# A change to a kernel

A Trainium2 kernel in raw Bass. Each change is traced through the code before it is run; then its result is given, and at the end why.

## The inputs

From the reference program:

~~~python
D_MODEL = 1024
BATCH = 1
SEQ = 1024
DEPTH = 1
DEC_BATCH = 8
DEC_SEQ = 16
PAST_LEN = 512
CHUNK = 64
Q_BLOCK = 128
MIX_DIM = D_MODEL
SSD_WIDTH = MIX_DIM // 2
SSD_HEADDIM = 64
SSD_HEADS = SSD_WIDTH // SSD_HEADDIM
SSD_GROUPS = 2
SSD_HPG = SSD_HEADS // SSD_GROUPS
SSD_STATE = 128
SSD_CONV = 4
SSD_CHUNK = CHUNK
SSD_CONV_DIM = SSD_WIDTH + 2 * SSD_GROUPS * SSD_STATE
DA_WIDTH = MIX_DIM - SSD_WIDTH
DA_DK = 64
DA_DV = 2 * DA_DK
DA_HEADS = DA_WIDTH // DA_DV
REL_BUCKETS = 32
REL_MAX_DIST = 128
D_FF = ((8 * D_MODEL // 3 + 127) // 128) * 128
FFN_CONV = 3
EPS = 1e-6
IN_DIM = SSD_WIDTH + SSD_CONV_DIM + SSD_HEADS + 3 * DA_WIDTH
SPLITS = [SSD_WIDTH,
          SSD_WIDTH + SSD_CONV_DIM,
          SSD_WIDTH + SSD_CONV_DIM + SSD_HEADS,
          SSD_WIDTH + SSD_CONV_DIM + SSD_HEADS + DA_WIDTH,
          SSD_WIDTH + SSD_CONV_DIM + SSD_HEADS + 2 * DA_WIDTH]
kernel_name = 'hybrid_ssd_diffattn_streaming_encoder_step'
~~~

The reference program's inputs, by name, type and shape:

~~~text
x_prompt: float32 [1, 1024, 1024]
x_sample: float32 [8, 16, 1024]
c_prompt: float32 [1, 1024]
c_sample: float32 [8, 1024]
cache_k: float32 [1, 8, 512, 4, 128]
cache_v: float32 [1, 8, 512, 4, 128]
state_ssm: float32 [1, 8, 8, 64, 128]
state_ssm_conv: float32 [1, 8, 3, 1024]
state_ffn_conv: float32 [1, 8, 2, 5632]
w_ada: float32 [1, 1024, 6144]
b_ada: float32 [1, 6144]
norm_mix_w: float32 [1, 1024]
w_in: float32 [1, 1024, 3080]
ssm_conv_w: float32 [1, 4, 1024]
ssm_conv_b: float32 [1, 1024]
ssm_dt_bias: float32 [1, 8]
ssm_a_log: float32 [1, 8]
ssm_d: float32 [1, 8]
ssm_norm_w: float32 [1, 512]
lambda_q1: float32 [1, 64]
lambda_k1: float32 [1, 64]
lambda_q2: float32 [1, 64]
lambda_k2: float32 [1, 64]
attn_subln_w: float32 [1, 128]
rel_bias: float32 [32, 4]
w_out: float32 [1, 1024, 1024]
norm_ffn_w: float32 [1, 1024]
w_up: float32 [1, 1024, 5632]
ffn_conv_w: float32 [1, 3, 5632]
ffn_conv_b: float32 [1, 5632]
w_down: float32 [1, 2816, 1024]
final_norm_w: float32 [1024]
~~~

## The kernel

This version passes the check below. Parts that the changes do not touch are left out, as marked.

~~~python
from contextlib import ExitStack
import numpy as np
import concourse.bass as bass
from concourse import mybir
F32 = mybir.dt.float32
F32R = mybir.dt.float32r
ALU = mybir.AluOpType
ACT = mybir.ActivationFunctionType
AX = mybir.AxisListType
P = 128
D = 1024
KT = D // P
SEQ, NB, TS, PAST = 1024, 8, 16, 512
T = SEQ + NB * TS
NT = T // P
NPT = SEQ // P
HS, HP, HN = 8, 64, 128
NH, DK, DV = 4, 64, 128
# ... lines 19 to 25 left out
TG = 384
NG = T // TG
XB_W = 3 + SEQ + NB * (TS + 3)
def constants():
# ... lines 30 to 57 left out
    at, cols = 0, {}
    for k, v in c.items():
        cols[k] = (at, at + v.shape[1])
        at += v.shape[1]
    return np.concatenate([np.asarray(v, np.float32) for v in c.values()], 1), cols, onehot[0:32].astype(np.float32)
def build(nc, a, o):
# ... lines 64 to 71 left out
    x2_d = dram("x2_scratch", (T, D))
# ... lines 73 to 75 left out
    def at(name, shape, off, dt=F32):
        n = int(np.prod(shape[1:])) * 4
        assert off + n <= top, (name, off + n - top)
        return nc.alloc_sbuf_tensor_at(name, shape, dt, offset=off)
    def keep(name, shape, dt=F32):
        off = cursor[0]
        cursor[0] = off + (int(np.prod(shape[1:])) * 4 + 31) // 32 * 32
        return at(name, shape, off, dt)
    class Region:
        def __init__(self, off, end):
            self.off, self.end = off, end
        def __call__(self, name, shape, dt=F32):
# ... lines 88 to 90 left out
            return at(name, shape, off, dt)
    CONST = keep("CONST", [P, NCONST])
    def C(name, rows=P, c0=0, c1=None):
        lo, hi = ccols[name]
        return CONST[0:rows, lo + c0:(hi if c1 is None else lo + c1)]
# ... lines 96 to 98 left out
    XSQ = [at(f"x_squares_unread{i}", [P, D], cursor[0] - (i + 1) * D * 4) for i in range(2)]
# ... lines 100 to 113 left out
    SSY = keep("y_squares", [P, 2 * NT])
    HB = keep("head_vectors", [P, 4, HS])
    DT = keep("dt", [P, NT, HS])
    DTA = keep("dt_a", [P, NT, HS])
    dtt_off = cursor[0]
    DTT = keep("dt_tmp", [P, 2, NT, HS])
    sm_off = cursor[0]
    SM = keep("decay_logs", [P, 176])
    L1 = at("row_sum_1", [P, NH * NPT], sm_off)
    EL = at("eps_of_rows", [P, NH * NPT + 1], sm_off + 4 * NH * NPT)
    ESM = keep("decays", [P, 176])
    KEEP_END = cursor[0]
    R1 = cursor[0]
    R2 = R1 + 2 * KT * T * 4
    R3 = R2 + KT * T * 4
    R4 = R3 + 4 * T * 4
    r = Region(xr_off, xr_off + 8192)
    CROW = r("cond_rows", [NCOND, D])
    CROWS = r("cond_silu", [NCOND, D])
    r = Region(R4, R4 + 2 * (XB_W + T) * 4)
# ... lines 134 to 140 left out
    r = Region(R1, R2)
    HH = r("h_hi", [P, KT, T], F32R)
    HL = r("h_lo", [P, KT, T], F32R)
    HALF = KT // 2 * T * 4
    WA = [at(f"w_ada{i}", [P, KT, 512], R1 + off) for i, off in enumerate((2 * HALF, 0, HALF, 3 * HALF))]
    XIN = at("x_T", [P, NT, KT, P], R2)
    XBC = at("xbc_T", [P, 8, T], R2)
    ZT = at("z_T", [P, 4, T], R3)
# ... lines 149 to 151 left out
    GR = at("gate_rows", [NCOND, 2, D], xr_off)
    r = Region(R4, top)
    XRAW = r("conv_in", [P, 2, XB_W])
    CACC = r("conv_acc", [P, 2, T])
# ... lines 156 to 158 left out
    DTROW = r("dt_by_heads", [HS, T])
    CT = r("cond_T", [P, KT, 32])
    BVEC = r("bias_by_distance", [NH, 384])
    TAILR = at("ssm_tail_rows", [27, D], xr_off)
# ... lines 163 to 172 left out
    CD = at("ssd_chunk_decay", [P, NPT, HS], dtt_off)
# ... lines 174 to 178 left out
    QT = r("q_T", [P, NH, T])
    KTT = r("k_T", [P, NH, T])
    r = Region(R4, top)
    VTOK = r("v_rows", [P, NT, 512])
    tmpa_off = r.off
    TMPA = r("kv_tmp_a", [P, T])
    BH = at("bias_hi", [P, NH, 256], tmpa_off, F32R)
    BL = at("bias_lo", [P, NH, 256], xr_off + 4096, F32R)
    BIASS = at("bias_sample", [P, 144], tmpa_off + 4096)
    TMPB = at("kv_tmp_b", [P, T], xr_off)
    brev_off = tmpa_off + 4096 + 576
    BREV3 = at("bias_flipped_a", [P, 3, 256], brev_off)
    BREV1 = at("bias_flipped_b", [P, 256], xr_off + 4608)
    BREVS = at("bias_flipped_sample", [P, 144], xr_off + 4608 + 1024)
    r = Region(R1, R2)
# ... lines 194 to 198 left out
    VC = [r("v_cache_a", [P, 4, 512]), at("v_cache_b", [P, 4, 512], R2)]
    OT = r("o_T", [P, NH, T])
    ATB = [r("attn_T_a", [P, D])]
    IDR = r("ident_r", [P, P], F32R)
    BIASP = at("bias_prompt", [P, NH, 256], R1)
    ATB.append(at("attn_T_b", [P, D], xr_off))
    KTS = at("k_cache_T", [P, 2, NH, 512], R1)
# ... lines 206 to 209 left out
    OB = r("o_rows_s", [P, P])
    r = Region(xr_off, xr_off + 8192)
    PX = r("probs_new", [P, NB, P])
    r = Region(xr_off + 4096, xr_off + 8192)
    QBD = r("q_blocks", [P, NH, NB, 32])
# ... lines 215 to 222 stand in the diff
    XA = r("x_new", [P, 3, D])
    GMS = r("gate_sample", [P, D])
    XT_ = r("x_tmp", [P, 2, 512])
    GMP = r("gate_prompt", [P, D])
    XM = [[XR[:, 0, :], XR[:, 1, :], X0C[:, :]]] + [[XA[:, jj, :] for jj in range(3)]] * 2
    FROW = at("ffn_conv_rows", [20, 2 * DFF], R4)
# ... lines 229 to 244 left out
    SQJ = at("squares_unread", [P, D], ff - 4 * TG * 4)
# ... lines 246 to 256 left out
    N2R = [[at(f"h2_raw{i}", [P, KT, P], off)
# ... lines 258 to 268 left out
    FROWS = at("ffn_tail_rows", [18, 2 * DFF], h2b)
    ctx = ExitStack()
    with ctx:
        PS = ctx.enter_context(nc.psum_tensor("PS", [P, 8, 512], F32))
        sems = {}
        def sem(name):
            if name not in sems:
                sems[name] = ctx.enter_context(nc.semaphore(name))
            return sems[name]
        count = {}
        def step(e, ins, name):
            count[name] = count.get(name, 0) + 1
            ins.then_inc(sem(name), 1)
            e.wait_ge(sem(name), count[name])
        def mark(ins, name):
            count[name] = count.get(name, 0) + 1
            ins.then_inc(sem(name), 1)
# ... lines 286 to 292 stand in the diff
            return sem(of), ONCE[of].index(name) + 1
        def again(e, name):
            e.wait_ge(sem(name), count[name])
        PHASES = ["ssd", "proj_qkv", "attn_prompt", "attn_sample", "ffn"]
# ... lines 297 to 318 left out
        IN_ORDER = [(n, g) for g in range(NG) for n in range(2)] + [(n, g) for n in range(2, 24) for g in range(NG)]
        def in_done(n):
            return max(q for q, (m, _) in enumerate(IN_ORDER) if m == n) + 1
        def unit_used(n):
            if n < N_OUT0:
                return sem("proj"), in_done(n)
            if n < N_FFN0:
                return sem("out_used"), n - N_OUT0 + 1
# ... lines 327 to 332 left out
        def cols_unit(w, c0):
            return w[0, :, c0:c0 + P].rearrange("(k p) n -> p k n", p=P)
# ... lines 335 to 338 left out
        for c0 in IN_COLS:
            units.append(cols_unit(a["w_in"], c0))
        N_OUT0 = len(units)
# ... lines 342 to 367 left out
        MOD_ACT = [[(g, k) for g in range(NG) for k in HALVES[0]],
# ... lines 369 to 372 left out
        MOD_LO = [[i for i, (g, _) in enumerate(sum(MOD_DVE, [])) if g == group][-1] + 1 for group in range(NG)]
        MOD_LO[2] += 1
        SUMMED = [MIXED.index(("d", 0, FT - 1)), MIXED.index(("d", 0, 2 * FT - 1))]
        SQUARES_AT = {SUMMED[gg] + 2 + jj: (gg, jj) for gg in range(2) for jj in range(3)}
# ... lines 377 to 382 stand in the diff
        def score_bank(i, m):
            return 2 * m if i >= 4 else 4 + m
        PIECES = [sum(1 + (TILE_ORDER[u % NPT] >= 4) for u in range(t)) for t in range(NH * NPT + 1)]
        @block.sync
        def _(sp):
# ... lines 388 to 412 left out
            def pair_in(i):
                if i >= 2:
                    sp.wait_ge(sem("ada_used"), 4 + i - 1)
                c0 = LATE_SECTIONS[i // 4] * D
                for t in range(2):
                    k = 2 * (i % 4) + t
                    sp.dma_start(UA[2 * (i % 2) + t][:, :], a["w_ada"][0, k * P:(k + 1) * P, c0:c0 + D])\
# ... lines 420 to 434 left out
        def _(pe):
            ident = C("ident")
            def turn(out, src, rows=P):
                return pe.transpose(out, src, C("ident", rows, 0, rows))
            pe.wait_ge(sem("cond_in"), 48)
            pe.wait_ge(*once("cond_silu"))
# ... lines 441 to 459 left out
            def ada_sum(c):
# ... lines 461 to 463 left out
                for k in range(4):
                    mm = pe.matmul(PS[:, 6 + c % 2, k * NCOND:(k + 1) * NCOND], MR[:, c % 2, k * P:(k + 1) * P],
                                   C("cond_sum"), start=True, stop=True)
# ... lines 467 to 476 left out
            for j in range(NT):
                x_turn(j)
                if j == 5:
                    pe.wait_ge(*once("cond_T"))
# ... lines 481 to 483 left out
            pe.wait_ge(sem("xT_dve"), NT)
            pe.wait_ge(sem("xT_act"), NT)
# ... lines 486 to 518 left out
            def late_sum(s):
                pe.wait_ge(sem("ada_row"), 4 + s + 1)
                pe.wait_ge(sem("ada_sum_out"), 4 + s)
                if s < 2:
                    for half in range(2):
                        mm = pe.matmul(PS[0:NCOND, 4 + half, :], C(f"cond_sum{half}"), MRL[:, :], start=True, stop=True)
                else:
                    for k in range(KT):
                        mm = pe.matmul(PS[:, 6, k * NCOND:(k + 1) * NCOND], MRL[:, (k % 4) * P:(k % 4 + 1) * P],
                                       C(f"cond_sum{k // 4}"), start=True, stop=True)
# ... lines 529 to 567 left out
            pe.wait_ge(*once("dt_by_heads"))
# ... lines 569 to 576 left out
            pe.wait_ge(*once("dta"))
# ... lines 578 to 586 left out
            def ssd_in(j):
                cols = slice(j * P, (j + 1) * P)
# ... lines 589 to 592 left out
                else:
                    pe.wait_ge(sem("proj_out"), 36)
                    pe.wait_ge(sem("xbc_silu"), 8)
                    pe.wait_ge(*once("tail_rows"))
                    pe.wait_ge(*once("sums_out"))
# ... lines 598 to 614 left out
            def ssd_out(j):
                cols = slice(j * P, (j + 1) * P)
# ... lines 617 to 642 left out
            pe.wait_ge(*once("state_rows"))
            ssd_in(NPT)
            def h0_turn(pr):
                pe.wait_ge(sem(f"h0_in{pr}"), 16)
                if pr == 0:
                    pe.wait_ge(sem("ssd_m"), NT)
                    pe.wait_ge(sem("z_rows"), NT)
# ... lines 650 to 655 left out
            for pr in range(4):
# ... lines 657 to 666 left out
                if pr == 0:
                    pe.wait_ge(sem("xde"), NT)
                    pe.wait_ge(sem("seg_exp"), NT)
# ... lines 670 to 682 left out
            pe.wait_ge(sem("bc_rows"), NT)
            pe.wait_ge(sem("h_new"), 4)
            def kv_turn(i):
# ... lines 686 to 689 left out
                for j in range(NT):
                    mm = turn(PS[:, 4 + j // 3, (j % 3) * P:(j % 3 + 1) * P], src[:, j * P:(j + 1) * P])
                mm.then_inc(sem("kv_turned"), 1)
            def yn_turn(j):
# ... lines 694 to 696 left out
                for k in range(4):
                    mm = turn(PS[:, 3 + 4 * (j % 2), k * P:(k + 1) * P], ZT[:, k, j * P:(j + 1) * P])
# ... lines 699 to 709 left out
            for h in range(NH):
                pe.matmul(PS[:, 6 + h // 2, (h % 2) * 256:(h % 2 + 1) * 256], C("flip"),
                          BREV3[:, h, :] if h < 3 else BREV1[:, :], start=True, stop=True)
            pe.matmul(PS[:, 5, 0:144], C("flip16"), BREVS[:, :], start=True, stop=True)\
# ... lines 714 to 716 left out
            def scores(s):
                h, i = blocks[s]
                W = (i + 1) * P
# ... lines 720 to 723 left out
                for c0 in range(0, W, 512):
                    c1 = min(W, c0 + 512)
                    for m in range(2):
                        pe.matmul(PS[:, S[m] + c0 // 512, 0:c1 - c0], QT[m * DK:(m + 1) * DK, h, i * P:(i + 1) * P],
                                  KTT[m * DK:(m + 1) * DK, h, c0:c1], start=True, stop=c1 <= lo)
                if s == 0:
                    pe.wait_ge(*once("bias_ready"))
# ... lines 731 to 745 left out
            def attn_values(t):
# ... lines 747 to 750 left out
                for k in range(i + 1):
                    mm = pe.matmul(PS[:, 7, 0:P], VTOK[:, k, h * DV:(h + 1) * DV],
# ... lines 753 to 793 left out
            pe.wait_ge(*once("q_blocks"))
# ... lines 795 to 811 left out
            pe.wait_ge(sem("attn_s"), NB)
            turn(PS[:, 6, 320:448], OB[:, :]).then_inc(sem("attn_s_T"), 1)
            phase_end(pe, "attn_sample")
            def o_sum(i):
# ... lines 816 to 839 stand in the diff
                                pe.wait_ge(sem("mix_out"), 6 * (g - 1) + 2 * jj + half + 1)
                            lhs = slice((3 * g + jj) * P, (3 * g + jj + 1) * P)
                            ws = slice(half * 512, (half + 1) * 512)
                            out = PS[:, 2 * jj + half, :]
                            pe.matmul(out, YH[:, f, lhs], WH[n % 3][:, ws], start=(f == 0), stop=False)
                            pe.matmul(out, YH[:, f, lhs], WL[n % 3][:, ws], start=False, stop=False)
                            mm = pe.matmul(out, YL[:, f, lhs], WH[n % 3][:, ws], start=False, stop=(f == KT - 1))
                            if f == KT - 1 and 2 * jj + half < 5:
# ... lines 848 to 854 stand in the diff
                                      FROW[:, c * P:(c + 1) * P], 20)
                        mm.then_inc(sem("pe_once"), 1)
                    if g == 2 and f in OUT_NORM_AT:
                        turn_tile(OUT_NORM_AT.index(f))
# ... lines 859 to 886 left out
            for s, (kind, grp, i) in enumerate(MIXED):
                n = N_MIXED + s
                weights_ready(pe, n)
                if kind == "u":
                    if i == 0:
                        pe.wait_ge(sem("h_lo"), NT)
# ... lines 893 to 896 left out
                gg, f = divmod(i, FT)
# ... lines 898 to 901 left out
                for jj in range(3):
                    for half in range(2):
                        if f == 0 and gg >= 1:
                            pe.wait_ge(sem("down_out"), 6 * (gg - 1) + 2 * jj + half + 1)
                        lhs = slice(jj * P, (jj + 1) * P)
                        ws = slice(half * 512, (half + 1) * 512)
# ... lines 908 to 928 left out
        def _(ve):
# ... lines 930 to 934 left out
            ve.wait_ge(*once("cond_turned"))
# ... lines 936 to 944 left out
            def setup_cols():
# ... lines 946 to 950 left out
                ve.wait_ge(*once("setup_turned"))
# ... lines 952 to 973 left out
            def modulate(blocks):
                for g, k in blocks:
                    n = 3 if g < 2 else 2
                    cols = slice(g * TG, g * TG + n * P)
                    x = XIN[:, 3 * g:3 * g + n, k, :]
                    hi = HH[:, k, cols].bitcast(F32).rearrange("p (j n) -> p j n", j=n)
                    lo = HL[:, k, cols].rearrange("p (j n) -> p j n", j=n)
                    ve.wait_ge(sem("mod_hi"), MOD_HI[g, k])
                    if g == 2:
                        mark(ve.tensor_tensor(lo, x, hi, ALU.subtract), "mod_lo")
                        continue
                    ch(ve.scalar_tensor_tensor(out=x, in0=x, scalar=AM[:, k, 0:1], in1=hi, op0=ALU.mult, op1=ALU.subtract))
# ... lines 986 to 994 left out
            for j in range(6, NT):
# ... lines 996 to 1087 left out
            ve.wait_ge(*once("dt_raw"))
            out(ve.tensor_copy(DTROW[:, :].rearrange("p (g n) -> p g n", g=NG), PS[0:HS, 4:7, 0:TG]), "dve_once")
            ve.wait_ge(*once("dt_turned"))
# ... lines 1091 to 1095 left out
            ve.wait_ge(*once("dt_ln"))
# ... lines 1097 to 1107 left out
            ve.wait_ge(*once("sums"))
            out(ve.tensor_copy(SM[:, :], PS[:, 7, 0:176]), "dve_once")
            ve.wait_ge(*once("tails_turned"))
            ve.wait_ge(sem("gates_out"), 32)
            out(ve.tensor_copy(TAILR[:, :].rearrange("p (a n) -> p a n", a=2), PS[0:27, 4:6, :]), "dve_once")
            ve.wait_ge(*once("decays"))
# ... lines 1114 to 1134 left out
            def ssd_tile_out(j):
# ... lines 1136 to 1155 left out
                out(ve.tensor_tensor(ZT[:, :, j * P:(j + 1) * P], YX[:, :].rearrange("p (k n) -> p k n", k=4),
                                     ZT[:, :, j * P:(j + 1) * P], ALU.mult), "ssd_y")
# ... lines 1158 to 1164 left out
            ve.wait_ge(*once("state_turned"))
# ... lines 1166 to 1173 left out
            for pr in range(4):
                if pr % 2 == 0:
                    if pr:
                        ve.wait_ge(sem("h_add"), pr)
                    out(ve.tensor_tensor(SEG[:, 1, :, :], BC2[0][:, pr // 2, :].unsqueeze(1).to_broadcast([P, NB, P]),
                                         C("inblk").unsqueeze(2).to_broadcast([P, NB, P]), ALU.mult), "b_blocks")
# ... lines 1180 to 1187 left out
                again(ve, "dve_step")
                out(ve.tensor_tensor(H0[pr], H0[pr], PS[:, 3:5, :].rearrange("p b n -> p (b n)"), ALU.add), "h_new")
            ve.wait_ge(sem("ssd_out"), NT)
            ve.wait_ge(*once("yo_rows"))
# ... lines 1192 to 1194 left out
            def y_rows(j):
                for g in range(2):
                    y = ZT[:, 2 * g:2 * g + 2, j * P:(j + 1) * P]
                    mark(ve.tensor_scalar(y, y, SSY[:, 2 * j + g:2 * j + g + 1], None, ALU.mult),
                         "dve_step" if g == 0 else "yn")
            def y_cols(j):
                ve.wait_ge(sem("yn_turned"), j + 1)
                mark(ve.tensor_tensor(ZT[:, :, j * P:(j + 1) * P], PS[:, 3 + 4 * (j % 2), :].rearrange("p (k n) -> p k n", k=4),
                                      VCOL[:, 16:20].unsqueeze(2).to_broadcast([P, 4, P]), ALU.mult), "y_cols")
            ve.wait_ge(*once("ssy_sd"))
            ch(ve.reciprocal(SSY[:, :], SSY[:, :]))
            y_rows(0)
            for j in range(NT):
                if j + 1 < NT:
# ... lines 1209 to 1225 left out
            ve.wait_ge(*once("bias_turned"))
            mark(ve.tensor_copy(BIASP[:, 0:2, :], PS[:, 6, :].rearrange("p (h n) -> p h n", h=2)), "dve_step")
            mark(ve.tensor_copy(IDR[:, :], C("ident")), "dve_step")
            mark(ve.tensor_copy(BIASS[:, :], PS[:, 5, 0:144]), "dve_step")
            ch(ve.tensor_copy(BIASP[:, 2:4, :], PS[:, 7, :].rearrange("p (h n) -> p h n", h=2)))
            ch(ve.tensor_tensor(BIASP[:, :, P:2 * P], BIASP[:, :, P:2 * P],
                                C("future").unsqueeze(1).to_broadcast([P, NH, P]), ALU.add))
            ch(ve.tensor_copy(BH[:, :, :], BIASP[:, :, :]))
            out(ve.tensor_tensor(BL[:, :, :], BIASP[:, :, :], BH[:, :, :].bitcast(F32), ALU.subtract), "dve_once")
# ... lines 1235 to 1248 left out
            for s in range(NBK + 1):
                if s < NBK:
                    h, i = blocks[s]
                    W = (i + 1) * P
                    for m in range(2):
# ... lines 1254 to 1256 left out
                        c0 = 512 * score_bank(i, m)
                        mark(ve.tensor_reduce(MX[:, 2 * (s % 2) + m:2 * (s % 2) + m + 1], PSF[:, c0:c0 + W], AX.X,
# ... lines 1259 to 1263 left out
            ch(ve.tensor_scalar(EL[:, 0:NH * NPT], EL[:, 0:NH * NPT], -1.0, DV * EPS, ALU.add, ALU.mult))
# ... lines 1265 to 1268 left out
            for m in range(2):
                for h in range(NH):
                    ins = ve.tensor_copy(QBD[m * DK:(m + 1) * DK, h, :, m * TS:(m + 1) * TS],
                                         QT[m * DK:(m + 1) * DK, h, SEQ:T].rearrange("p (b t) -> p b t", b=NB))
                    if (m, h) != (1, NH - 1):
                        mark(ins, "dve_step")
            again(ve, "dve_step")
# ... lines 1276 to 1282 left out
            def weights(b):
# ... lines 1284 to 1289 left out
                out(ve.tensor_scalar(CSEL[:, b % 2, :], C("pick"), RL[:, 0:1], None, ALU.mult), "combine")
# ... lines 1291 to 1294 left out
            for b in range(NB):
# ... lines 1296 to 1301 left out
                out(ve.tensor_reduce(MX[:, b % 2:b % 2 + 1], S, AX.X, ALU.max, negate=True), "row_max_s")
                if b + 1 < NB:
                    keys_out(b + 1)
                weights(b)
                if b >= 1:
# ... lines 1307 to 1343 stand in the diff
                    x = X[b // 2][:, (b % 2) * 512:(b % 2 + 1) * 512]
                    mark(ve.tensor_tensor(x, x, tmp[:, b % 2, :], ALU.add), added)
                for b in range(6):
                    bank_done(b)
                    if b >= 2:
                        again(ve, added)
                    mark(ve.tensor_tensor(tmp[:, b % 2, :], PS[:, b, :], gates[b // 2][:, (b % 2) * 512:(b % 2 + 1) * 512],
                                          ALU.mult), read)
                    if b >= 1:
# ... lines 1353 to 1360 stand in the diff
                    else:
                        ve.wait_ge(sem("out_used"), (g + 1) * KT)
                    ve.wait_ge(sem(f"rows_in{b // 2}"), 16 * (g + 1))
                if g == 2:
                    first_six_normed()
                gate_and_add(mix_done, [GMS if 3 * g + jj == NPT else GMP for jj in range(3)], XM[g], XT_, "mix_out", "x_new")
                if g == 1:
                    ve.wait_ge(*once("ffn_turned"))
# ... lines 1369 to 1388 left out
            def conv(grp, buf, dst, c, bias):
                LP, n = (NA, NA) if grp == 0 else (256, TG)
                for t in range(3 - grp):
                    w = FFNC[:, c, t:t + 1]
                    for part, src in enumerate(parts(grp, buf, t)):
                        d = dst[:, 0:LP] if part == 0 else dst[:, LP:n].rearrange("p (b t) -> p b t", b=NB)
                        if t == 0 and grp == 0 and bias:
# ... lines 1396 to 1402 left out
                    again(ve, "dve_step")
# ... lines 1404 to 1433 left out
            def late_raw(jj):
                def inc(ins, half):
                    out(ins, "h_raw")
                for half in range(2):
# ... lines 1438 to 1456 left out
                    again(ve, "dve_step")
# ... lines 1458 to 1473 left out
            def w_lo(n):
                if n >= NU or not lo_on_dve(n):
                    return
                ve.wait_ge(sem("w_hi"), n + 1)
                mark(ve.tensor_tensor(WL[n % 3][:, :], WR[:, n % 3, :], WH[n % 3][:, :].bitcast(F32), ALU.subtract),
# ... lines 1479 to 1504 left out
        def _(ac):
# ... lines 1506 to 1510 left out
            def load(dst, src, name):
                dma_count[name] = dma_count.get(name, 0) + 16
                ac.dma_start(dst, src).then_inc(sem(name), 16)
            def of_samples(i):
                return bass.AP(gates_d.tensor, (i * NCOND + 1) * D, [[D, NB], [0, TS], [1, D]])
            def w_hi(n):
                if n >= NU:
                    return
                if n >= 3:
                    ac.wait_ge(*unit_used(n - 3))
                ac.wait_ge(sem(f"w_raw{n % 3}"), 16 * (n // 3 + 1))
                mark(ac.activation(WH[n % 3][:, :], WR[:, n % 3, :], ACT.Copy), "w_hi")
# ... lines 1523 to 1526 left out
            def x_stats(g):
# ... lines 1528 to 1534 left out
                mark(ac.activation(STAT[:, 3 * g:3 * g + 3], STAT[:, 48 + 3 * g:51 + 3 * g], ACT.Sqrt, bias=C("eps"),
                                   scale=1.0 / D), "x_sd")
# ... lines 1537 to 1567 left out
            def modulated_hi(blocks):
                for g, k in blocks:
                    n = 3 if g < 2 else 2
                    cols = slice(g * TG, g * TG + n * P)
# ... lines 1572 to 1607 left out
            for q in range(6):
                in_rows_out(*IN_ORDER[q])
                if q == 4:
                    w_hi(3)
            xbc_silu(0)
            for n in range(2, 12):
                w_hi(n + 2)
                if n == 10:
                    mark(ac.activation(HB[:, 3, :], HB[:, 1, :], ACT.Exp), "act_step")
                    mark(ac.activation(LAM[:, 0:2], LAM[:, 0:2], ACT.Exp), "act_step")
                    ac.wait_ge(*once("dt_n"))
                    ch(ac.activation(DTT[:, 0, :, :], DTT[:, 1, :, :], ACT.Exp))
                    out(ac.activation(DTT[:, 1, :, :], DTT[:, 0, :, :], ACT.Ln, bias=1.0), "act_once")
                if 2 <= n < 8:
                    ac.wait_ge(sem("tails"), n - 1)
                for g in range(NG):
# ... lines 1624 to 1627 left out
            def h0_load(pr):
                load(H0[pr].rearrange("p (b n) -> p b n", b=NB), h0_d[pr * P:(pr + 1) * P, :, :], f"h0_in{pr}")
            ac.wait_ge(*once("sums_out"))
            out(ac.activation(ESM[:, :], SM[:, :], ACT.Exp), "act_once")
            def ssd_squares(j):
                ac.wait_ge(sem("ssd_y"), j + 1)
                for g in range(2):
                    ch(ac.activation(YSQ[:, :, :], ZT[:, 2 * g:2 * g + 2, j * P:(j + 1) * P], ACT.Square,
                                     accum_out=SSY[:, 2 * j + g:2 * j + g + 1]))
            for j in range(NT):
# ... lines 1638 to 1642 left out
                mark(ac.activation(BC2[j % 2][:, :, :], PS[:, 2, :].rearrange("p (g n) -> p g n", g=4), ACT.Copy),
                     "bc_rows")
                ac.wait_ge(sem("seg"), j + 1)
                mark(ac.activation(SEG[:, j % 2, :, :], PS[:, 3:5, :].rearrange("p b (h n) -> p (b h) n", n=P), ACT.Exp),
                     "seg_exp")
                mark(ac.activation(ZT[:, :, j * P:(j + 1) * P], PS[:, 1, :].rearrange("p (k n) -> p k n", k=4), ACT.Copy),
# ... lines 1649 to 1654 left out
            for j in (NT - 2, NT - 1):
                ssd_squares(j)
            phase_end(ac, "ssd")
            out(ac.activation(SSY[:, :], SSY[:, :], ACT.Sqrt, bias=C("eps"), scale=1.0 / 256), "act_once")
            for n in range(12, 24):
                w_hi(n + 2)
# ... lines 1661 to 1665 left out
                for g in range(NG):
# ... lines 1667 to 1669 left out
                    cols = slice(g * TG, (g + 1) * TG)
                    if i < 0:
                        ins = ac.activation(QT[:, n - 12, cols], src, ACT.Copy, scale=DK ** -0.5)
                    elif i < 4:
                        ins = ac.activation(KTT[:, i, cols], src, ACT.Copy)
                    else:
                        ins = ac.activation((TMPA if i % 2 == 0 else TMPB)[:, cols], src, ACT.Copy)
                    mark(ins, "proj_out")
            phase_end(ac, "proj_qkv")
            def kc_load(b):
                load(KC[:, b % 2, :, :], a["cache_k"][0, b].rearrange("(k p) h n -> p k (h n)", p=P), f"kc_in{b % 2}")
            def vc_load(b):
                load(VC[b % 2][:, :, :], a["cache_v"][0, b].rearrange("(k p) h n -> p k (h n)", p=P), f"vc_in{b % 2}")
# ... lines 1683 to 1688 left out
            def exps(s, m):
                i, q = blocks[s][1], s % 2
                W, c0 = (i + 1) * P, 512 * score_bank(i, m)
# ... lines 1692 to 1694 left out
                mark(ac.activation(PR[:, q, m, 0:W], PSF[:, c0:c0 + W], ACT.Exp, bias=MX[:, 2 * q + m:2 * q + m + 1],
                                   accum_out=L1[:, s:s + 1] if m == 0 else LS[:, q:q + 1]), "exp")
            def attn_T_out(t, piece):
                W = (blocks[t][1] + 1) * P
# ... lines 1699 to 1701 left out
                c0, c1 = 512 * piece, min(W, 512 * piece + 512)
                mark(ac.activation(ATB[t % 2][:, c0:c1], PS[:, 6, 0:c1 - c0], ACT.Copy), "attn_T")
            def o_rows_out(t):
                h, i = blocks[t]
                ac.wait_ge(sem("o"), t + 1)
                mark(ac.activation(OT[:, h, i * P:(i + 1) * P], PS[:, 7, 0:P], ACT.Copy), "o_out")
# ... lines 1708 to 1718 left out
            def keys_out(b):
                for h in (0, 2):
# ... lines 1721 to 1723 left out
                    mark(ac.activation(KTS[:, b % 2, h, :], PS[:, 0, :], ACT.Copy), "kc_T_act")
            def o_out(b):
                mark(ac.activation(OT[:, :, SEQ + b * TS:SEQ + (b + 1) * TS],
                                   PS[:, 6, 320:448].rearrange("p (h n) -> p h n", h=NH)[:, :, 0:TS], ACT.Copy), "act_step")
            def attn_out(b):
# ... lines 1729 to 1733 left out
                else:
                    ac.wait_ge(*once("q_blocks"))
                if b >= 1:
                    o_out(b - 1)
                for k in range(5):
                    mark(ac.activation(ATS[:, k, :, 0:TS], PS[:, 6, k * 64:(k + 1) * 64].rearrange("p (h n) -> p h n", h=NH),
                                       ACT.Copy), "act_step" if k < 4 else "attn_s")
            keys_out(0)
            ac.wait_ge(*once("q_blocks"))
            vc_load(1)
            for b in range(NB):
# ... lines 1745 to 1753 left out
                mark(ac.activation(PSS[b % 2][:, :], PSF[:, s0:s0 + PAST + TS], ACT.Exp, bias=MX[:, b % 2:b % 2 + 1],
                                   accum_out=LS[:, b % 2:b % 2 + 1]), "exp_s")
                if b >= 1:
                    attn_out(b - 1)
            attn_out(NB - 1)
# ... lines 1759 to 1800 stand in the diff
                    if (g, f) == (0, 4):
                        load(GMS[:, :], of_samples(0), "gm_in")
                    if (g, f) in ((0, 5), (2, 4)):
                        for jj in range(3):
                            if g == 0:
                                ac.wait_ge(sem(f"rows_in{jj}"), 16)
                            else:
                                ac.wait_ge(sem(f"rows_out{jj}"), 16)
                            load(XA[:, jj, :], x_all[3 * (1 + g // 2) + jj], f"rows_in{jj}")
                    if (g, f) == (2, 0):
# ... lines 1811 to 1813 left out
                        ac.wait_ge(*once("ffn_turned"))
# ... lines 1815 to 1819 left out
            def last_sd(jj, n):
                out(ac.activation(STAT[:, 36 + jj:36 + jj + n], STAT[:, 44 + jj:44 + jj + n], ACT.Sqrt, bias=C("eps"),
                                  scale=1.0 / D), "y_sd")
# ... lines 1823 to 1825 left out
            def late_fetch(jj):
                load(XR[:, jj % 2, :], x2_tile(6 + jj), f"xr_in{jj % 2}")
            def late_stats(jj):
# ... lines 1829 to 1831 left out
                out(ac.activation(STAT[:, jj:jj + 1], STAT[:, 48 + jj:49 + jj], ACT.Sqrt, bias=C("eps"),
                                  scale=1.0 / D), "h_sd")
            def late_split(jj):
                ac.wait_ge(sem("h_raw"), 2 * (6 + jj + 1))
                mark(ac.activation(FH[1][:, :, jj * P:(jj + 1) * P], N2R[1][jj], ACT.Copy), "h_hi")
            def g_hi(grp, i):
# ... lines 1838 to 1840 left out
                gg, f = divmod(i, FT)
                ac.wait_ge(sem("gated"), FT * grp + f + 1)
                mark(ac.activation(GH[i % 2][:, :], GT[:, f, gg * TG:(gg + 1) * TG], ACT.Copy), "g_hi")
            def silu(grp, f):
# ... lines 1845 to 1851 left out
                mark(ac.activation(CGS[grp][:, 0:n], CG[grp][:, 0:n], ACT.Silu, bias=FFNC[:, FT + f, 3:4]), "gate_silu")
            for i, (u, g) in enumerate(UP_ORDER):
                f = u // 2
                last = up_done(0, u) == i + 1
                if g == 0 and (u == 0 or u >= 3):
                    w_hi(N_FFN0 + u + 2)
# ... lines 1858 to 1861 left out
                mark(ac.activation(U[:, 2 + g * TG:2 + (g + 1) * TG], PS[:, i % 8, 0:TG], ACT.Copy), "up_out")
                if u < 2 and last:
                    w_hi(N_FFN0 + u + 3)
# ... lines 1865 to 1875 left out
            for s, (kind, grp, i) in enumerate(MIXED):
                n = N_MIXED + s
                w_hi(n + 2)
                if kind == "u":
# ... lines 1880 to 1885 left out
                    if f >= 1 and i % 2:
                        again(ac, "gate_silu")
# ... lines 1888 to 1893 left out
                    mark(ac.activation(U[:, 2:258], src[:, 0:256], ACT.Copy), "act_step")
                    mark(ac.activation(smp[:, :, 2:2 + TS], src[:, 256:TG].rearrange("p (b t) -> p b t", b=NB),
                                       ACT.Copy), "act_step")
                    if i % 2 == 0:
                        ins = ac.activation(V[:, 0:TG], src, ACT.Identity, scale=tap, bias=FFNC[:, f, 3:4])
                    else:
                        ins = ac.activation(V[:, 0:TG], src, ACT.Copy, scale=tap)
# ... lines 1901 to 1908 left out
                if (kind, grp) == ("d", 0):
# ... lines 1910 to 1916 left out
                    if i == SPLIT_AT[2]:
                        load(FG[:, :], gates_d[1, 0:1, :].to_broadcast([P, D]), "fg_in")
                        load(FNW[:, :], a["final_norm_w"].rearrange("(o d) -> o d", o=1).to_broadcast([P, D]), "fg_in")
                        load(FGS[:, :], of_samples(1), "fg_in")
                        for jj in range(3):
                            load(YA[:, jj, :], x2_tile(jj), f"rows_in{jj}")
                    if i == FT + 12:
                        for jj in range(3):
                            ac.wait_ge(sem(f"rows_out{jj}"), 16 * (2 + 1))
                            load(YA[:, jj, :], x2_tile(3 + jj), f"rows_in{jj}")
# ... lines 1927 to 1932 left out
                if (kind, grp, i) == ("d", 1, 8):
                    for jj in range(3):
                        ac.wait_ge(sem(f"rows_out{jj}"), 16 * (2 + 2))
                        load(YA[:, jj, :], x2_tile(6 + jj), f"rows_in{jj}")
# ... lines 1937 to 1941 left out
        def _(gp):
            def w_lo(n):
# ... lines 1944 to 1947 left out
                gp.wait_ge(sem("w_hi"), n + 1)
                mark(gp.tensor_tensor(WL[n % 3][:, :], WR[:, n % 3, :], WH[n % 3][:, :].bitcast(F32), ALU.subtract), "w_lo")
            def store(dst, src, name):
                gp.dma_start(dst, src).then_inc(sem(name), 16)
            gp.wait_ge(*once("bias_vec"))
# ... lines 1953 to 1955 left out
            def norm_tile(n0, jj, raw, hi, lo):
                gp.wait_ge(sem("h_hi"), n0 + jj + 1)
                c0 = jj * P
# ... lines 1959 to 1970 left out
            gp.wait_ge(*once("dta"))
# ... lines 1972 to 1974 left out
            gp.wait_ge(*once("tail_rows"))
# ... lines 1976 to 1978 left out
            def store_state():
                gp.wait_ge(*once("state_rows"))
# ... lines 1981 to 2035 left out
            for g in range(3):
                for f in range(KT):
                    w_lo(N_OUT0 + g * KT + f + 2)
                    if g == 0 and f in (3, 5):
                        y = f // 2
                        cols = slice(y * TG, (y + 1) * TG)
                        gp.wait_ge(sem("y_hi"), y + 1)
# ... lines 2043 to 2112 left out
~~~

## The check

Each version is built for the chip and then run in the instruction-level simulator with its race detector on. The run must end, and the outputs must be finite and agree with the reference within bounds. A version can fail by a data race, a semaphore race, a deadlock, NaN or inf, wrong values, a read of memory that it has not written, or a refusal by the build. The simulator fills memory that was never written with NaN and refuses most reads of bytes that still belong to an earlier tile.

## Change 1, to the kernel above

~~~diff
--- before.py
+++ after.py
@@ -215,8 +215,9 @@
     YH = at("y_hi", [P, KT, T], R2, F32R)
     YL = at("y_lo", [P, KT, T], R1, F32R)
     r = Region(R4, top)
-    SQ = r("o_squares", [P, 4, 512])
-    RST = r("o_rstd", [P, NT, 512])
+    SQ = r("o_squares", [P, 4, TG])
+    RST = r("o_rstd", [P, NG * NH, TG])
+    ORAW = at("o_normed", [P, 4, TG], R1 + KT * T * 4 + 4096)
     r = Region(R1 + KT * T * 4, R2)
     X0C = r("x_new_first", [P, D])
     r.off += 8192
@@ -286,7 +287,7 @@
         ONCE = {
             "pe_once": ["cond_turned", "setup_turned", "dt_raw", "dt_turned", "tails_turned", "sums", "state_turned", "yo_rows", "bias_turned", "ffn_turned"],
             "dve_once": ["cond_T", "bias_vec", "dt_by_heads", "dt_n", "dta", "sums_out", "tail_rows", "state_rows", "bias_ready", "q_blocks"],
-            "act_once": ["cond_silu", "dt_ln", "decays", "ssy_sd", "o_rstd"],
+            "act_once": ["cond_silu", "dt_ln", "decays", "ssy_sd"],
         }
         def once(name):
             of = next(k for k, v in ONCE.items() if name in v)
@@ -377,6 +378,8 @@
         Y_SD_AT = {SUMMED[gg] + 4: gg for gg in range(2)}
         Y_FINAL_AT = {SUMMED[gg] + 5 + jj: (gg, jj) for gg in range(2) for jj in range(3)}
         TURN_AT, SPLIT_AT, TAIL_AT = [0, 1, 4], [1, 2, 5], 7
+        NC = NG * NH
+        O_SUMS_BEFORE = {0: range(0, 4), 1: range(4, 6), 3: range(6, 8), 4: range(8, 10), 5: range(10, 12)}
         LATE_FETCH, LATE_STATS = 2 * FT - 8, [2 * FT - 5, 2 * FT - 4]
         LATE_SECTIONS = [2, 5, 3, 4]
         TILE_ORDER = [7, 0, 6, 1, 5, 2, 4, 3]
@@ -816,24 +819,25 @@
                 if i >= 2:
                     pe.wait_ge(sem("o_ln"), i - 1)
                 pe.wait_ge(sem("o_sq"), i + 1)
-                pe.matmul(PS[:, 6 + i % 2, :], C("ones"), SQ[:, i % 4, :], start=True, stop=False)
-                for q in range(4):
-                    h, j = divmod(4 * i + q, NT)
+                pe.matmul(PS[:, 6 + i % 2, 0:TG], C("ones"), SQ[:, i % 4, :], start=True, stop=False)
+                g, h = divmod(i, NH)
+                for q in range(3):
+                    j = 3 * g + q
                     row = h * NPT + TILE_ORDER.index(j) if j < NPT else NH * NPT
                     mm = pe.matmul(PS[:, 6 + i % 2, q * P:(q + 1) * P], EL[:, row:row + 1].to_broadcast([P, P]), ident,
-                                   start=False, stop=q == 3)
+                                   start=False, stop=q == 2)
                 mm.then_inc(sem("o_sum"), 1)
             for g in range(3):
                 for f in range(KT):
                     n = N_OUT0 + g * KT + f
-                    if g == 0 and f < 3:
-                        for i in range(3 * f, 3 * f + 3):
+                    if g == 0:
+                        for i in O_SUMS_BEFORE.get(f, ()):
                             o_sum(i)
                     weights_ready(pe, n)
                     if f < 4:
                         pe.wait_ge(*((sem("yz_lo"), 1) if g == 0 else (sem("yz_lo_late"), g)))
                     else:
-                        pe.wait_ge(sem("yo_lo"), ((f - 4) * T + (g + 1) * TG - 1) // 512 + 1)
+                        pe.wait_ge(sem("yo_lo"), NH * g + f - 4 + 1)
                     for jj in range(3):
                         for half in range(2):
                             if f == 0 and g >= 1:
@@ -848,7 +852,7 @@
                                 mm.then_inc(sem("out_bank"), 1)
                     mm.then_inc(sem("out_used"), 1)
                     if (g, f) == (1, KT - 1):
-                        pe.wait_ge(sem("o_ln"), NT)
+                        pe.wait_ge(sem("o_ln"), NC)
                         pe.wait_ge(sem("ffn_rows"), 48)
                         for c in range(2 * FT):
                             mm = turn(PS[:, 6 + c // FT, (c % FT) * 20:(c % FT + 1) * 20],
@@ -1307,37 +1311,45 @@
                     o_rows(b - 1)
             o_rows(NB - 1)
             phase_end(ve, "attn_sample")
-            OTF = OT[:, :, :].rearrange("p h t -> p (h t)")
-            for i in range(NT):
-                if i == 3:
-                    ve.wait_ge(sem("y_hi"), 1)
-                    mark(ve.tensor_tensor(YL[:, 0:4, 0:TG], ZT[:, :, 0:TG], YH[:, 0:4, 0:TG].bitcast(F32), ALU.subtract),
-                         "yz_lo")
+            def o_cols(i):
+                g, h = divmod(i, NH)
+                return h, slice(g * TG, (g + 1) * TG)
+            def o_square(i):
+                h, cols = o_cols(i)
                 if i >= 4:
                     ve.wait_ge(sem("o_sum"), i - 3)
-                o_c = OTF[:, i * 512:(i + 1) * 512]
-                mark(ve.tensor_tensor(SQ[:, i % 4, :], o_c, o_c, ALU.mult), "o_sq")
-            YLF = YL[:, :, :].rearrange("p k t -> p (k t)")
-            YHF = YH[:, :, :].rearrange("p k t -> p (k t)")
+                mark(ve.tensor_tensor(SQ[:, i % 4, :], OT[:, h, cols], OT[:, h, cols], ALU.mult), "o_sq")
             def o_normed(i):
-                if i < 4:
-                    ve.wait_ge(sem("o_sum"), NT)
-                else:
+                h, cols = o_cols(i)
+                if i >= 4:
                     ve.wait_ge(sem("yo_lo"), i - 3)
-                mark(ve.scalar_tensor_tensor(out=SQ[:, i % 4, :], in0=OTF[:, i * 512:(i + 1) * 512],
+                mark(ve.scalar_tensor_tensor(out=ORAW[:, i % 4, :], in0=OT[:, h, cols],
                                              scalar=VCOL[:, 20:21], in1=RST[:, i, :],
                                              op0=ALU.mult, op1=ALU.mult), "yo_raw")
             def o_low(i):
+                h, cols = o_cols(i)
                 ve.wait_ge(sem("yo_hi"), i + 1)
-                c0 = 4 * T + i * 512
-                mark(ve.tensor_tensor(YLF[:, c0:c0 + 512], SQ[:, i % 4, :], YHF[:, c0:c0 + 512].bitcast(F32),
+                mark(ve.tensor_tensor(YL[:, 4 + h, cols], ORAW[:, i % 4, :], YH[:, 4 + h, cols].bitcast(F32),
                                       ALU.subtract), "yo_lo")
-            ve.wait_ge(*once("o_rstd"))
-            for i in range(NT + 2):
-                if i < NT:
-                    o_normed(i)
-                if i >= 2:
-                    o_low(i - 2)
+            def o_group(i0, i1):
+                for i in range(i0, i1 + 2):
+                    if i < i1:
+                        o_normed(i)
+                    if i >= i0 + 2:
+                        o_low(i - 2)
+            o_square(0)
+            o_square(1)
+            ve.wait_ge(sem("y_hi"), 1)
+            mark(ve.tensor_tensor(YL[:, 0:4, 0:TG], ZT[:, :, 0:TG], YH[:, 0:4, 0:TG].bitcast(F32), ALU.subtract),
+                 "yz_lo")
+            for i in range(2, 6):
+                o_square(i)
+            ve.wait_ge(sem("o_rstd"), 1)
+            o_group(0, NH)
+            for i in range(6, NC):
+                o_square(i)
+            ve.wait_ge(sem("o_rstd"), 2)
+            o_group(NH, NC)
             def gate_and_add(bank_done, gates, X, tmp, read, added):
                 def add(b):
                     ve.wait_ge(sem(read), count[read] - (1 if b < 5 else 0))
@@ -1353,8 +1365,8 @@
                         add(b - 1)
                 add(5)
                 again(ve, added)
-            ve.wait_ge(sem("gm_in"), 32)
             for g in range(3):
+                ve.wait_ge(sem("gm_in"), 16 if g == 0 else 32)
                 def mix_done(b):
                     if b < 5:
                         ve.wait_ge(sem("out_bank"), 5 * g + b + 1)
@@ -1759,42 +1771,56 @@
             ac.wait_ge(sem("attn_s_T"), NB + 1)
             o_out(NB - 1)
             phase_end(ac, "attn_sample")
-            YHF = YH[:, :, :].rearrange("p k t -> p (k t)")
             def y_hi(g):
                 cols = slice(g * TG, (g + 1) * TG)
                 mark(ac.activation(YH[:, 0:4, cols], ZT[:, :, cols], ACT.Copy), "y_hi")
             def o_ln(i):
                 ac.wait_ge(sem("o_sum"), i + 1)
-                mark(ac.activation(RST[:, i, :], PS[:, 6 + i % 2, :], ACT.Ln, bias=C("eps"), scale=1.0 / DV), "o_ln")
+                mark(ac.activation(RST[:, i, :], PS[:, 6 + i % 2, 0:TG], ACT.Ln, bias=C("eps"), scale=1.0 / DV), "o_ln")
+            def o_rstd(i0, i1):
+                again(ac, "o_ln")
+                mark(ac.activation(RST[:, i0:i1, :], RST[:, i0:i1, :], ACT.Exp, scale=-0.5), "o_rstd")
             def o_hi(i):
+                g, h = divmod(i, NH)
                 ac.wait_ge(sem("yo_raw"), i + 1)
-                c0 = 4 * T + i * 512
-                mark(ac.activation(YHF[:, c0:c0 + 512], SQ[:, i % 4, :], ACT.Copy), "yo_hi")
+                mark(ac.activation(YH[:, 4 + h, g * TG:(g + 1) * TG], ORAW[:, i % 4, :], ACT.Copy), "yo_hi")
             for jj in range(3):
                 load(XM[0][jj], x_all[jj], f"rows_in{jj}")
             load(GMP[:, :], gates_d[0, 0:1, :].to_broadcast([P, D]), "gm_in")
             y_hi(0)
             w_hi(N_OUT0 + 2)
-            for f in range(3):
-                for i in range(3 * f, 3 * f + 3):
-                    o_ln(i)
-                if f >= 1:
-                    w_hi(N_OUT0 + f + 2)
-                if f < 2:
-                    y_hi(f + 1)
-            again(ac, "o_ln")
-            mark(ac.activation(RST[:, :, :], RST[:, :, :], ACT.Exp, scale=-0.5), "act_once")
-            for i in range(NT):
+            for i in range(NH):
+                o_ln(i)
+            o_rstd(0, NH)
+            for i in range(NH):
                 o_hi(i)
-                if i in (1, 5):
-                    w_hi(N_OUT0 + 5 + i // 4)
+            w_hi(N_OUT0 + 3)
+            o_ln(4)
+            o_ln(5)
+            y_hi(1)
+            w_hi(N_OUT0 + 4)
+            w_hi(N_OUT0 + 5)
+            o_ln(6)
+            o_ln(7)
+            y_hi(2)
+            w_hi(N_OUT0 + 6)
+            o_ln(8)
+            o_ln(9)
+            w_hi(N_OUT0 + 7)
+            o_ln(10)
+            o_ln(11)
+            o_rstd(NH, NC)
+            for i in range(NH, NC):
+                o_hi(i)
+                if i in (5, 7, 9):
+                    w_hi(N_OUT0 + 8 + (i - NH) // 2)
             x2_tile = lambda j: x2_d[j * P:(j + 1) * P, :]
             for g in range(3):
                 for f in range(KT):
-                    if g or f >= 5:
+                    if (g, f) >= (1, 1):
                         w_hi(N_OUT0 + g * KT + f + 2)
                     if (g, f) == (0, 4):
-                        ac.wait_ge(sem("yo_lo"), NT)
+                        ac.wait_ge(sem("yo_lo"), NC)
                         load(FROW[0:3, :], a["ffn_conv_w"][0], "ffn_rows")
                         load(FROW[3:4, :], a["ffn_conv_b"], "ffn_rows")
                         load(FROW[4:20, :], a["state_ffn_conv"][0].rearrange("b t c -> (b t) c"), "ffn_rows")
~~~

### Trace

**Step 1. Hunks, in order.**
- Layout: SQ becomes [P,4,384] and RST [P,12,384] at R4. New ORAW [P,4,384] at R1+36864+4096.
- ONCE: "o_rstd" leaves "act_once" and becomes a semaphore of its own.
- NC=12 and O_SUMS_BEFORE are added.
- PE: `o_sum` uses 384 columns of bank 6 or 7, with (g,h)=divmod(i,4). Sums are spread over f, and the yo_lo count is re-indexed.
- PE: the guard before the turns becomes o_ln>=12.
- VE: squares, normalisation and low parts run in two groups, through ORAW.
- VE: the gm_in wait moves into the g loop, 16 for g=0 and 32 after.
- ACT: Ln/Exp/hi in two groups, w_hi calls interleaved anew, yo_lo wait NC.

**Step 2. Space of SQ and RST.** SQ is 4·384·4=6144 bytes and RST 12·384·4=18432, 24576 in all against 8192+18432 before. FROW at R4 shares these bytes. ACT loads it after `ac.wait_ge(sem("yo_lo"), NC)`, when every RST read is behind.

**Step 3. Does ORAW land on live data?** From R1+36864, X0C takes 0..4096, the skip 4096..12288, XA 12288..24576, GMS ..28672, XT_ ..32768, GMP ..36864. ORAW is 6144 bytes at 4096..10240, inside the skip, so no out-projection buffer printed there is touched. OT is the buffer to fear. It is 18432 bytes and comes after VC a and the left-out lines 194 to 198, so its offset cannot be formed. GMS and XA are loaded only after all yo_lo while X0C and GMP load at once, which would suit an OT lying under XA, GMS and XT_, but that is only an inference. This place stays open.

**Step 4. Sum index.** i=0 gives g=0,h=0 and j=0,1,2; i=6 gives g=1,h=2 and j=3,4,5; i=11 gives g=2,h=3 and j=6,7,8, where j=8 takes row NH*NPT=32. EL has 33 columns, so the index is legal. The first matmul covers columns 0:384 with start=True, and three adds cover 128 each. Bank 6 or 7 is reused at i after `pe.wait_ge(sem("o_ln"), i - 1)`, so Ln of i-2 has read that bank.

**Step 5. Slots.** Square i>=4 waits o_sum>=i-3, so PE has finished slot i%4. At i=4 that is 1, at i=11 it is 8. SQ is no longer overwritten by the normalised values. ORAW slot i%4 is rewritten after yo_lo>=i-3, and o_low(i-4) itself waited for yo_hi, so both readers are finished. RST[0:4] is read by VE while ACT writes RST[4:12]; these are disjoint. `again(ac, "o_ln")` stands before each Exp with count 4 and then 12, closing the same-engine read after write.

**Step 6. Could the new order deadlock?** VE does squares 0,1, yz_lo after y_hi(0), then 2..5; squares 4 and 5 need o_sum 1 and 2. PE sums 0..3 need o_ln up to 2, which ACT issues before anything that needs VE's group. ACT's o_hi(0..3) need yo_raw, issued after o_rstd=1. PE f=0 then needs only yz_lo and weights.
- w_hi(+3) needs out_used 1: f=0.
- o_sum 4,5 before f=1 need o_sq 6 and o_ln 4: given.
- w_hi(+4), w_hi(+5) need out_used 2 and 3. f=1 and f=2 use weights +1 and +2: ready.
- o_sum 6,7 before f=3 need o_sq 8, squared after group 0.
- w_hi(+6) needs out_used 4. o_sum 8,9 stand before f=4, and f=4 needs yo_lo>=1.
- w_hi(+7) needs out_used 5. o_sum 10,11 stand before f=5, then o_rstd reaches 2.
- Within o_hi 4..11, w_hi(+8), (+9), (+10) need out_used 6, 7 and 8. f=7 needs yo_lo 4, already given by group 0.

The main loop resumes at (1,1) with +11, so each unit is made once. No cycle appears.

**Step 7. yo_lo count at PE.** NH*g+f-4+1: (0,4) waits 1, (1,4) waits 5, (2,7) waits 12. o_low goes in i=4g+h order, so each count names the right block.

**Step 8. The gm_in wait.** The old line was `ve.wait_ge(sem("gm_in"), 32)`: both transfers complete. The new line waits 16 at g=0. Two DMAs raise this semaphore: `load(GMP[:, :], ..., "gm_in")` near the start of ACT's phase, and `load(GMS[:, :], of_samples(0), "gm_in")` at (0,4). Does 16 mean that GMP has landed?

A DMA's 16 comes from up to 16 engines finishing independently. The Trainium skill (DMA page) warns that two DMAs in flight on one semaphore let a wait pass early, because the later one's early completions fill the count, and that HWDGE posts 16−k at once. It also says completion is not FIFO per issuing engine. So GMP must be complete before GMS is issued, or the 16 must be consumed before then.

Between the two loads ACT waits on proj, o_sum, o_ln, yo_raw, w_raw, out_used and yo_lo. None of these is raised after a wait on gm_in: VE's only printed gm_in wait comes after o_group(NH, NC), and yo_lo=12 is reached before it. No printed ACT wait names gm_in. When yo_lo reaches 12, ACT may issue GMS while VE goes on to its 16 wait; the two are unordered. GMP completions (say 10) and GMS completions (6) can then satisfy it.

**Step 9. Is the order supplied elsewhere?** The XA loads raise rows_in again at (0,5), and there ACT first does `ac.wait_ge(sem(f"rows_in{jj}"), 16)`, so increments come in order. The GMS load at (0,4) has no such line. Group 0 reads only GMP, since 3g+jj==8 occurs at g=2, so asking for 16 is right in purpose but not protected.

**Step 10. Weighing.** Sums, slots, counts and queue orders close. OT against ORAW stays open. The gm_in wait of 16 is a fault on the printed lines: two unordered sets of increments can meet it, whatever the timing of a particular run. The forecast is a semaphore race on gm_in, between GMP's and GMS's increments at VE's g=0 wait.

Verdict before the run: it fails with a semaphore race (chance of passing: 14 in 100).

### Result

The version failed with a semaphore race.

~~~text
SemaphoreRace: Activation (I-14804) increments semaphore 224:gm_in from 16 to 32 and is not ordered after DVE (I-11741)'s wait for it >= 16, which can be met by Activation (I-14717) (incremented it to 16) and also by this update: on hardware the wait may pass after either.
~~~

## Trying a fix

Steps 8 and 9 name it: I-14717 is the GMP load taking gm_in to 16, I-14804 the GMS load taking it to 32, and DVE's I-11741 the g=0 wait. ACT must wait for GMP's 16 before issuing GMS, as its printed rows_in loads already do.

~~~diff
--- before.py
+++ after.py
@@ -1826,4 +1826,5 @@
                         load(FROW[4:20, :], a["state_ffn_conv"][0].rearrange("b t c -> (b t) c"), "ffn_rows")
                     if (g, f) == (0, 4):
+                        ac.wait_ge(sem("gm_in"), 16)
                         load(GMS[:, :], of_samples(0), "gm_in")
                     if (g, f) in ((0, 5), (2, 4)):
~~~

The GMS increments now come after the increments that DVE's wait for 16 counts, so only GMP can meet that wait. ACT issues GMP without depending on gm_in, so the added wait closes no cycle, and the later target of 32 is unchanged. The remaining risk is ORAW against OT, whose offset rests on left-out lines, or another fault that this message hid. The original buffer order makes an overlap seem unlikely. Chance of passing: 83 in 100.

The patched version passed the check.

The pass confirms that making `GMS` wait for `GMP` clears the race; the patched version was not run on a chip. This cures the fault and keeps the wait of 16; in exchange, `GMS` and whatever follows it in ACT's queue are held until `GMP` has landed. "ACT must wait" is too strong: a separate semaphore for `GMS` would also serve. Of the printed `rows_in` loads, only those at (0,5) follow such a wait. The forecast's remark on `ORAW` and `OT` rested on left-out lines.

## Why change 1 failed

The deciding rule is on the Trainium skill's DMA page: two in-flight DMAs sharing a semaphore can satisfy a wait before the first has landed. Before the change, the wait for 32 protected these lines, since it asked for the total of both loads. On a chip VE could multiply by a `GMP` not fully landed. The page records such stale reads on trn2.

The trace in hindsight. Step 8 decided it: it set the wait of 16 against both loads on `gm_in` and found no wait holding `GMS` back. Step 9 confirmed it with the contrasting `rows_in` wait. The split of 10 and 6 in step 8 is only an illustration.

Recounted: 6144+18432=24576 bytes; `ORAW` lies at 4096..10240 inside the skipped 4096..12288; `yo_lo` waits 1, 5 and 12; `out_used` waits 1 to 8 for units +3 to +10.

Step 3 rested on left-out lines for the offset of `OT`. The patched version keeps `ORAW` where it was and passed, so the simulator shows no harmful overlap there. It also keeps the orders of steps 4 to 7, and its added wait closed no cycle, so step 6's finding of no deadlock holds in the simulator.

To carry over. When a wait is lowered to the first of several DMAs on one semaphore, check that the later DMA is issued only after that wait or after the first DMA's completion; otherwise add that order, give the later DMA its own semaphore, or leave the wait at the total.
